# A change to a kernel

A Trainium2 kernel in Tile for eight cores. Each change is traced through the code before it is run; then its result is given, and at the end why.

## The inputs

From the reference program:

~~~python
D_MODEL = 1024
BATCH = 1
SEQ = 512
DEPTH = 2
N_EVEN = (DEPTH + 1) // 2
N_ODD = DEPTH // 2
ATTN_HEADS = 4
QK_DIM = 64
V_DIM = 2 * QK_DIM
ATTN_WIDTH = ATTN_HEADS * V_DIM
Q_BLOCK = 128
LRU_WIDTH = D_MODEL // 2
LRU_HEADS = 4
LRU_HEAD_DIM = LRU_WIDTH // LRU_HEADS
CONV_WIDTH = 4
LRU_C = 8.0
LRU_MIN_RAD = 0.9
LRU_MAX_RAD = 0.999
Q_COLS = ATTN_HEADS * 2 * QK_DIM
K_COLS = ATTN_HEADS * 2 * QK_DIM
V_COLS = ATTN_WIDTH
IN_COLS = Q_COLS + K_COLS + V_COLS + 2 * LRU_WIDTH
MIX_WIDTH = ATTN_WIDTH + LRU_WIDTH
FOURIER_GROUPS = 4
FOURIER_GROUP_DIM = D_MODEL // FOURIER_GROUPS
D_FF = -(-8 * D_MODEL // (3 * 256)) * 256
EPS = 1e-6
kernel_name = 'hybrid_diffattn_rglru_fnet_encoder'
_drawn_inputs = setup_float32
def setup_float32(seed: int = 0) -> dict:
    key = jax.random.key(0)
    ks = jax.random.split(key, 24)
    f32 = jnp.float32
    D = D_MODEL
    nrm = lambda k, shape, s: jax.random.normal(k, shape, f32) * s
    gain = lambda k, shape: 1.0 + 0.05 * jax.random.normal(k, shape, f32)
    rad2 = jax.random.uniform(ks[20], (N_EVEN, 2, LRU_WIDTH), f32,
                              LRU_MIN_RAD ** 2, LRU_MAX_RAD ** 2)
    a0 = jnp.sqrt(rad2)
    return {
        'x': jax.random.normal(ks[0], (BATCH, SEQ, D), f32),
        'ln_mix_pre': gain(ks[1], (DEPTH, D)),
        'ln_mix_post': gain(ks[2], (DEPTH, D)),
        'ln_ffn_pre': gain(ks[3], (DEPTH, D)),
        'ln_ffn_post': gain(ks[4], (DEPTH, D)),
        'w_in': nrm(ks[5], (N_EVEN, D, IN_COLS), D ** -0.5),
        'w_mix_out': nrm(ks[6], (N_EVEN, MIX_WIDTH, D), MIX_WIDTH ** -0.5),
        'lambda_q1': nrm(ks[7], (N_EVEN, QK_DIM), 0.1),
        'lambda_k1': nrm(ks[8], (N_EVEN, QK_DIM), 0.1),
        'lambda_q2': nrm(ks[9], (N_EVEN, QK_DIM), 0.1),
        'lambda_k2': nrm(ks[10], (N_EVEN, QK_DIM), 0.1),
        'attn_subln': gain(ks[11], (N_EVEN, V_DIM)),
        'conv_w': nrm(ks[12], (N_EVEN, CONV_WIDTH, LRU_WIDTH), CONV_WIDTH ** -0.5),
        'conv_b': nrm(ks[13], (N_EVEN, LRU_WIDTH), 0.01),
        'lru_w_a': nrm(ks[14], (N_EVEN, 2, LRU_HEADS, LRU_HEAD_DIM, LRU_HEAD_DIM), LRU_HEAD_DIM ** -0.5),
        'lru_b_a': nrm(ks[15], (N_EVEN, 2, LRU_WIDTH), 0.01),
        'lru_w_i': nrm(ks[16], (N_EVEN, 2, LRU_HEADS, LRU_HEAD_DIM, LRU_HEAD_DIM), LRU_HEAD_DIM ** -0.5),
        'lru_b_i': nrm(ks[17], (N_EVEN, 2, LRU_WIDTH), 0.01),
        'lru_lambda': jnp.log(a0) - jnp.log1p(-a0),
        'w_fourier_out': nrm(ks[18], (N_ODD, D, D), D ** -0.5),
        'w_ffn_gate': nrm(ks[19], (DEPTH, D, D_FF), D ** -0.5),
        'w_ffn_up': nrm(ks[21], (DEPTH, D, D_FF), D ** -0.5),
        'w_ffn_down': nrm(ks[22], (DEPTH, D_FF, D), D_FF ** -0.5),
    }
def setup_float32(seed=0):
    import zlib
    import numpy as np
    out = dict(_drawn_inputs(seed))
    spreads = {}
    factors = {'lambda_q2': 5.371,
     'lambda_k2': 26.618,
     'lru_b_a': 51.938,
     'lru_b_i': 31.575,
     'lambda_q1': 64.0,
     'lambda_k1': 64.0}
    for name, (base, spread) in spreads.items():
        noise = np.random.default_rng([zlib.crc32(name.encode()), seed]).standard_normal(out[name].shape)
        drawn = base * np.exp(spread * noise) if base else spread * noise
        out[name] = __import__('jax').numpy.asarray(drawn.astype(out[name].dtype))
    for name, factor in factors.items():
        out[name] = (out[name] * factor).astype(out[name].dtype)
    return out
def setup_inputs():
    return {k: jnp.asarray(v).astype(jnp.bfloat16) for k, v in setup_float32(0).items()}
~~~

## The kernel

This version passes the check below. Parts that the changes do not touch are left out, as marked.

~~~python
import numpy as np
import ml_dtypes
import concourse.bass as bass
from concourse import mybir
BF = mybir.dt.bfloat16
F32 = mybir.dt.float32
I16 = mybir.dt.int16
ACT = mybir.ActivationFunctionType
OP = mybir.AluOpType
GROUPS = [list(range(8))]
ALL = ("core_a", "core_b", "hbm")
def input_shard_spec():
    return {
        "w_ffn_gate": (None, None, ALL),
        "w_ffn_up": (None, None, ALL),
    }
def _bf(a):
    return np.ascontiguousarray(a).astype(ml_dtypes.bfloat16)
def _tables():
    p = np.arange(128)
    t = {}
    t["c_id"] = _bf(np.eye(128))
    per = np.zeros((8, 128, 131))
    for c in range(8):
        for m in range(128):
            per[c, 64 * (c % 2) + m % 64, m] = 1.0
        per[c, :, 128] = 8.0 * 2.0 ** (-2.0 * (c // 2 + 1))
        per[c, :, 129 + c % 2] = 1.0
    t["c_per"] = _bf(per)
    d = np.arange(256)
    ang = 2 * np.pi * ((d[:, None] * d[None, :]) % 256) / 256.0
    fd = np.stack([np.cos(ang)[0:128], -np.sin(ang)[0:128]], axis=1) / 16.0
    t["c_fd"] = _bf(fd)
    fs = np.zeros((8, 128, 4, 128))
    for c in range(8):
        s = 64 * c + np.arange(64)
        q = np.arange(4)[None, :]
        tt = 64 * (p[:, None] // 16) + 32 * (q // 2) + 2 * (p[:, None] % 16) + q % 2
        a = 2 * np.pi * ((tt[:, :, None] * s[None, None, :]) % 512) / 512.0
        fs[c, :, :, :64] = np.cos(a) / np.sqrt(512.0)
        fs[c, :, :, 64:] = np.sin(a) / np.sqrt(512.0)
    t["c_fs"] = _bf(fs)
    return t
def kernel(tc, ins, outs):
    nc = tc.nc
    with (
        tc.sbuf_pool(name="const", bufs=1) as cp,
        tc.sbuf_pool(name="wts", bufs=1) as wp,
        tc.sbuf_pool(name="work", bufs=1) as sp,
# ... lines 50 to 62 left out
def _emit(tc, nc, ins, out, cp, wp, sp, pp):
    act, ve, pe, gp = nc.scalar, nc.vector, nc.tensor, nc.gpsimd
    tab = {k: nc.inline_tensor(v, name=k) for k, v in _tables().items()}
    def bank(k, dt=F32):
        return pp.tile([128, 512] if dt == F32 else [128, 1024], dt, name=f"bk{k}", tag=f"bk{k}")
    def load(o, i):
        return nc.sync.dma_start(out=o, in_=i)
    def sload(o, i):
        return nc.gpsimd.dma_start(out=o, in_=i)
    def table(name):
        act.preload_act_table_set(name)
    def after(later, earlier):
        tc.add_manual_dep(
            later.ins,
            earlier.ins.name,
            mybir.DependencyInfo(mybir.DependencyClass.Sync, mybir.DependencyReason.DATA),
        )
    NLE, EXPS, SILU = "natural_log_exp_and_others", "exp_and_others", "silu_and_others"
    x = ins["x"]
    w_in = ins["w_in"]
    xin = [sp.tile([128, 1024], BF, name=f"xin{i}", tag=f"A{i}") for i in range(4)]
    for i in range(4):
        load(xin[i][:], x[0, 128 * i : 128 * i + 128, :])
    ident = cp.tile([128, 128], BF, name="ident")
    act.dma_start(out=ident[:], in_=tab["c_id"][:, :])
    ident = ident[:]
    rows0 = cp.tile([16, 128], BF, name="rows0")
    act.dma_start(out=rows0[:], in_=ins["ln_mix_pre"][:, :].rearrange("l (c p) -> (l c) p", p=128))
    table(NLE)
    it = sp.tile([128, 896], mybir.dt.int32, name="it", tag="pT")
    gp.iota(it[:], pattern=[[-1, 896]], base=384, channel_multiplier=1)
    wz = cp.tile([128, 512], BF, name="wz")
    ve.memset(wz[:], 0.0)
    rows = cp.tile([8, 128], BF, name="rows")
    rows2 = cp.tile([32, 128], BF, name="rows2")
    ve.memset(rows2[:], 0.0)
    eps = cp.tile([128, 1], F32, name="eps")
    ve.memset(eps[:], 1e-6)
    identf = cp.tile([128, 128], F32, name="identf")
    ones = cp.tile([128, 128], BF, name="ones")
    ve.memset(ones[:], 1.0 / 128.0)
    tiny = cp.tile([128, 1], F32, name="tiny")
    ve.memset(tiny[:], 5.5e-20)
    xr = sp.tile([128, 516], BF, name="xr")
    ve.memset(xr[:], 0.0)
    def warm(n, rhs=None, k=7):
        ps = bank(k)
        for _ in range(n):
            if rhs is None:
                pe.matmul(ps[:], wz[:, 0:128], wz[:], start=True, stop=True)
            else:
                pe.matmul(ps[:, 0 : rhs.shape[-1]], wz[:, 0:128], rhs, start=True, stop=True)
# ... lines 115 to 117 left out
    def wcol(t, start, n):
        return load(t, w_in[0, :, bass.ds(start, n)].rearrange("(k p) n -> p k n", p=128))
    wxr = wp.tile([128, 8, 128], BF, name="wxr")
    wqk = wp.tile([128, 8, 128], BF, name="wqk")
    wyg = wp.tile([128, 8, 64], BF, name="wyg")
    wv = wp.tile([128, 8, 128], BF, name="wv")
# ... lines 124 to 128 left out
    lam4 = cp.tile([128, 4, 64], BF, name="lam4")
    for k, nm in enumerate(("lambda_q1", "lambda_k1", "lambda_q2", "lambda_k2")):
        load(lam4[:, k, :], ins[nm][0:1, :].to_broadcast([128, 64]))
    per = cp.tile([128, 131], BF, name="per")
    sload(rows[0:4, :], ins["conv_w"][0, :, bass.ds(head * 128, 128)])
    for k, nm in ((7, "lru_lambda"), (5, "lru_b_a"), (6, "lru_b_i")):
        sload(
            rows[k : k + 1, :].rearrange("o (d p) -> o d p", d=2),
            ins[nm][0:1, :, bass.ds(pid * 64, 64)],
        )
    sload(rows[4:5, :], ins["conv_b"][0:1, bass.ds(head * 128, 128)])
    sload(per[:], tab["c_per"][bass.ds(pid, 1), :, :].rearrange("o p c -> (o p) c"))
    sel = per[:, 0:128]
    wa = wp.tile([128, 2, 64], BF, name="wa")
    wi = wp.tile([128, 2, 64], BF, name="wi")
    for t, nm in ((wa, "lru_w_a"), (wi, "lru_w_i")):
        src = ins[nm][0, :, :, :, :].rearrange("d h p c -> d (h p) c")
        sload(t[:], src[:, bass.ds(head * 128, 128), bass.ds(par * 64, 64)].rearrange("d p c -> p d c"))
    sload(rows2[0:16, :], ins["ln_ffn_pre"][:, :].rearrange("l (c p) -> (l c) p", p=128))
    sload(rows2[16:17, :], ins["attn_subln"][0:1, :])
    wmo, gpost = {}, {}
    xres = [sp.tile([128, 256], BF, name=f"xres{f}") for f in range(2)]
    for l in range(2):
        for nm in ("ln_mix_post", "ln_ffn_post"):
            gpost[nm, l] = cp.tile([128, 256], BF, name=f"{nm}{l}")
    def load_xres(f, k):
        load(xres[f][32 * k : 32 * k + 32, :], x[0, bass.ds(pid * 64 + 32 * f, 32), 256 * k : 256 * k + 256])
    def load_gpost(nm, l, k):
        load(
            gpost[nm, l][32 * k : 32 * k + 32, :],
            ins[nm][l : l + 1, 256 * k : 256 * k + 256].to_broadcast([32, 256]),
        )
    src = ins["w_mix_out"][0, 512:1024, :].rearrange("(p q) c -> p q c", q=4)
    for q in range(4):
        wmo[4 + q] = wp.tile([128, 1024], BF, name=f"wmo{4 + q}", tag=f"wmo{4 + q}")
        load(wmo[4 + q][:], src[:, q, :])
        load_xres(0, q)
    for h in range(4):
        wmo[h] = wp.tile([128, 1024], BF, name=f"wmo{h}", tag=f"wmo{h}")
        load(wmo[h][:], ins["w_mix_out"][0, 128 * h : 128 * h + 128, :])
        load_xres(1, h)
    wgu, wd = {}, {0: {}, 1: {}}
    paced = []
    def pace(ld, dep=None):
        if dep is not None:
            after(ld, dep)
        elif len(paced) >= 4:
            after(ld, paced[-4])
        paced.append(ld)
    GATE, UP = ("w_ffn_gate", 0), ("w_ffn_up", 384)
    def load_gu(l, which, parts, dep=None):
        if l not in wgu:
            wgu[l] = wp.tile([128, 8, 736], BF, name=f"wgu{l}")
        t = wgu[l]
        n = 2 if l == 0 else 4
        for nm, o in which:
            src = ins[nm][l, :, :].rearrange("(k p) n -> p k n", p=128)
            for c in parts:
                cs = slice(8 // n * c, 8 // n * (c + 1))
                ld = load(t[:, cs, o : o + 352], src[:, cs, :])
                if l == 1:
                    pace(ld, dep)
                elif o == 0:
                    for k in range(2):
                        load_gpost("ln_mix_post", 0, 2 * c + k)
    def copy_gu(l):
        act.activation(wgu[l][:, :, 352:384], wgu[l][:, :, 704:736], ACT.Copy)
    CH = [(t, r) for t in range(3) for r in range(8)]
    def load_down(l, chunks, tag=None, dep=None):
        gated = dep is not None
        for n, (t, r) in enumerate(chunks):
            m = 128 if t < 2 else 96
            tg = tag[n] if tag else f"wd{t}_{r}"
            pool = sp if tg[0] in "AC" else wp
            w = pool.tile([128, 1024], BF, name=f"wd{l}_{t}_{r}", tag=tg)
            ld = load(w[0:m, :], ins["w_ffn_down"][l, 352 * r + 128 * t : 352 * r + 128 * t + m, :])
            if l == 1 or gated:
                pace(ld, dep if n < 3 else None)
            wd[l][t, r] = w
    load_gu(0, (GATE, UP), range(2))
    for n, (nm, l) in enumerate((("ln_ffn_post", 0), ("ln_mix_post", 1), ("ln_ffn_post", 1))):
        for c in range(2):
            load_down(0, CH[2 * n + c : min(4, 2 * n + c + 1)])
            for k in range(2):
                load_gpost(nm, l, 2 * c + k)
    def rsqrt(o, v, scale=1.0, bias=None):
        act.activation(o, v, ACT.Ln, bias=eps[:] if bias is None else bias, scale=scale)
        return act.activation(o, o, ACT.Exp, scale=-0.5)
    hnT = [sp.tile([128, 8, 256], BF, name=f"hnT{h}", tag=f"C{h}") for h in range(2)]
    jka = sp.tile([128, 512], BF, name="jka")
    jkd = sp.tile([128, 512], BF, name="jkd")
    ssq = sp.tile([128, 2, 4], F32, name="ssq")
    r0 = sp.tile([128, 4], F32, name="r0")
    pts = [[bank(2 * h + c, BF) for c in range(2)] for h in range(2)]
    bias = cp.tile([128, 896], F32, name="bias")
    ve.scalar_tensor_tensor(bias[:], it[:], -1.0, it[:], OP.mult, OP.min)
    warm(6)
    def stats(i):
        act.activation(jka[:], xin[i][:, 0:512], ACT.Square, accum_out=ssq[:, 0, i : i + 1])
        ve.tensor_tensor_reduce(
            jkd[:], xin[i][:, 512:1024], xin[i][:, 512:1024], 1.0, 0.0, OP.mult, OP.add, ssq[:, 1, i : i + 1]
        )
    def tpose(i):
        for k in range(8):
            o = 256 * (k % 4) + 128 * (i % 2)
            pe.transpose(pts[i // 2][k // 4][:, o : o + 128], xin[i][:, 128 * k : 128 * k + 128], ident)
    cols0 = cp.tile([128, 16], F32, name="cols0")
# ... lines 236 to 266 left out
    evac(1, 3)
    def proj(w, m, ps, h):
        for k in range(8):
            pe.matmul(ps[0:m, 256 * h : 256 * h + 256], w[:, k, :], hnT[h][:, k, :], start=(k == 0), stop=(k == 7))
# ... lines 271 to 285 left out
    rB = sp.tile([128, 512], F32, name="rB", tag="xnA")
    act.activation(rB[:], ps_b[:], ACT.Copy)
    cols = cp.tile([128, 8], F32, name="cols")
    ve.tensor_copy(cols[:], pc[:, 0:8])
    cwf, cbf, lf = cols[:, 0:4], cols[:, 4:5], cols[:, 5:8]
    hb = cp.tile([128, 2], F32, name="hb")
    la = cp.tile([128, 4], F32, name="la")
    ls4 = cp.tile([128, 2], F32, name="ls4")
# ... lines 294 to 298 left out
    diag = cp.tile([128, 4, 128], BF, name="diag")
# ... lines 300 to 306 left out
    slope = cp.tile([128, 1], F32, name="slope")
# ... lines 308 to 316 left out
    rB2 = sp.tile([128, 256], F32, name="rB2")
    for h in range(2):
        act.activation(rB2[64 * h : 64 * h + 64, :], ps_b[64 * h : 64 * h + 64, 256 * h : 256 * h + 256], ACT.Copy)
    xc = sp.tile([128, 512], BF, name="xc")
    act.activation(xc[:], ps_c[:], ACT.Identity, bias=cbf)
    lt = cp.tile([128, 64], F32, name="lt")
    lv = cp.tile([128, 6], F32, name="lv")
# ... lines 324 to 331 left out
    kT = sp.tile([64, 512], BF, name="kT")
    qT = sp.tile([64, 512], BF, name="qT")
    ve.tensor_tensor(kT[:], ps_qk[64:128, :], rB[64:128, :], OP.mult)
    ve.tensor_tensor(qT[:], ps_qk[0:64, :], rB[0:64, :], OP.mult)
    mx = sp.tile([128, 4], F32, name="mx")
    sm = sp.tile([128, 4], F32, name="sm")
    pn, pex, s = {}, {}, {}
    def score(i):
        ps_s = bank(i)
        pe.matmul(ps_s[:], qT[:, 128 * i : 128 * i + 128], kT[:], start=True, stop=True)
        s[i] = sp.tile([128, 512], F32, name=f"s{i}", tag=f"s{i}")
        ve.tensor_tensor_reduce(
            s[i][:], ps_s[:], bias[:, 384 - 128 * i : 896 - 128 * i], 1.0, -3.0e38, OP.add, OP.max, mx[:, i : i + 1]
        )
    def gate(w0, w1, bk):
        ps = bank(bk)
        pe.matmul(ps[0:64, :], w0, xc[:], start=True, stop=True)
        pe.matmul(ps[64:128, :], w1, xc[:, ::-1], start=True, stop=True)
        return ps
# ... lines 351 to 353 left out
    tr = sp.tile([128, 512], F32, name="tr")
    ti = sp.tile([128, 512], F32, name="ti")
    av = sp.tile([128, 512], F32, name="av")
    th = sp.tile([128, 512], F32, name="th")
    a2 = sp.tile([128, 512], F32, name="a2")
    y = sp.tile([128, 256], F32, name="y")
    y2 = sp.tile([128, 256], F32, name="y2")
    gl = sp.tile([128, 256], F32, name="gl")
    C = [slice(0, 256), slice(256, 512)]
# ... lines 363 to 378 left out
    def softmax_exp(i):
        pex[i] = sp.tile([128, 512], BF, name=f"pe{i}")
        act.activation(
            pex[i][:], s[i][:], ACT.Exp, bias=mx[:, i : i + 1], scale=0.125, accum_out=sm[:, i : i + 1]
        )
    def softmax_norm(i):
        ve.reciprocal(sm[:, i : i + 1], sm[:, i : i + 1])
        pn[i] = sp.tile([128, 512], BF, name=f"pn{i}")
        ve.tensor_scalar(pn[i][:], pex[i][:], sm[:, i : i + 1], None, OP.mult)
# ... lines 388 to 405 left out
    v = sp.tile([128, 4, 128], BF, name="v")
    pT = sp.tile([128, 4, 512], BF, name="pT", tag="pT")
    def p_trans(i):
        pt = bank((1, 2, 3, 4)[i], BF)
        for kc in range(4):
            pe.transpose(pt[:, 128 * kc : 128 * kc + 128], pn[i][:, 128 * kc : 128 * kc + 128], ident)
        return pt
    def p_evac(i, pt):
        ve.tensor_copy(pT[:, :, 128 * i : 128 * i + 128], pt[:, 0:512].rearrange("p (k q) -> p k q", k=4))
# ... lines 415 to 442 left out
    quad = cp.tile([128, 128], F32, name="quad")
    q32 = cp.tile([128, 32], F32, name="q32")
# ... lines 445 to 454 left out
    sq = sp.tile([128, 512], F32, name="sq", tag="a2")
    hh = sp.tile([128, 512], F32, name="hh", tag="tr")
# ... lines 457 to 460 left out
    def o_mm(i):
        q = slice(128 * i, 128 * i + 128)
        for kc in range(4):
            pe.matmul(ps_o[:, q], v[:, kc, :], pT[:, kc, q], start=(kc == 0), stop=(kc == 3))
# ... lines 465 to 472 left out
    S0 = sp.tile([128, 2], F32, name="S0")
    s2 = sp.tile([128, 2], F32, name="s2_in")
# ... lines 475 to 481 left out
    hs_ = sp.tile([128, 256], F32, name="hs_", tag="ti")
    rsend = sp.tile([64, 8, 64], BF, name="rsend")
    rsf = rsend[:].rearrange("p s f -> p (s f)")
    back = hh[64:128, ::-1]
# ... lines 486 to 488 left out
        sent = eng.tensor_tensor(rsf[:, c], hs_[p, :], gl[p, :], OP.mult)
    cols2 = cp.tile([128, 32], F32, name="cols2")
    ve.tensor_copy(cols2[:], pc[:, 0:32])
    gffn = [cols2[:, 0:8], cols2[:, 8:16]]
    sg = cp.tile([128, 1], F32, name="sg")
# ... lines 494 to 496 left out
    osend = sp.tile([128, 8, 64], BF, name="osend")
    act.activation(osend[:].rearrange("p s f -> p (s f)"), ps_o[:], ACT.Copy, scale=lv[:, 4:5])
    orecv = sp.tile([128, 8, 64], BF, name="orecv")
    rrecv = sp.tile([128, 4, 64], BF, name="rrecv")
    class Exchange:
        def __init__(self, outs):
            self.block = tc.collective(replica_groups=GROUPS, shared_outs=outs, sems=len(outs))
            self.cc = self.block.__enter__()
            self.sems = list(self.cc.sems)
        def send(self, o, i, **kw):
            rs = self.sems.pop(0)
            inc = self.cc.remote_dma_broadcast_einops(o, i, remote_sem=rs, **kw)
            self.cc.wait_inc(rs, inc, acquire=[o])
            if not self.sems:
                self.block.__exit__(None, None, None)
    X = Exchange([orecv[:], rrecv[:]])
    X.send(orecv[:], osend[:], rearrange="R p S f -> S p R f")
    X.send(rrecv[:], rsend[:], rearrange="R (p q) S f -> S (R p) q f", sizes={"q": 4})
    load_down(0, CH[4:12], dep=sent)
    warm(6, k=2)
    def coltile(ps, lhsT, w, first, last):
        for k in range(4):
            i = pe.matmul(
                ps[32 * k : 32 * k + 32, 0:256], lhsT, w[:, 256 * k : 256 * k + 256], start=first, stop=last
            )
        return i
    ps_m = [bank(6), bank(7)]
    ov = orecv[:].rearrange("p (h m) f -> p h m f", m=2)
    od, osq, ps_n, on = [], [], [], []
    for f in range(2):
        fs_ = slice(32 * f, 32 * f + 32)
        od.append(sp.tile([128, 4, 32], F32, name=f"od{f}"))
        ve.tensor_tensor(od[f][:], ov[:, :, 0, fs_], ov[:, :, 1, fs_], OP.add)
        osq.append(sp.tile([128, 128], BF, name=f"osq{f}"))
        act.activation(osq[f][:], od[f][:].rearrange("p h f -> p (h f)"), ACT.Square)
        ps_n.append(bank(3 + 2 * f))
    def o_norm(f):
        pe.matmul(ps_n[f][:, 0:128], ones[:], osq[f][:], start=True, stop=True)
        orr = sp.tile([128, 128], F32, name=f"orr{f}")
        rsqrt(orr[:], ps_n[f][:, 0:128], bias=lv[:, 5:6])
        on.append(sp.tile([128, 128], BF, name=f"on{f}"))
        ve.scalar_tensor_tensor(on[f][:], od[f][:].rearrange("p h f -> p (h f)"), sg[:], orr[:], OP.mult, OP.mult)
    def w_out_r(f):
        for k in range(4):
            coltile(ps_m[f], rrecv[:, k, 32 * f : 32 * f + 32], wmo[4 + k], k == 0, False)
    def w_out_o(f):
        for k in range(4):
            coltile(ps_m[f], on[f][:, 32 * k : 32 * k + 32], wmo[k], False, k == 3)
# ... lines 545 to 550 left out
    class Row:
        def __init__(self, f, ps, g, xold, s2, name, last=False):
            self.f, self.ps, self.g, self.xold, self.s2, self.last = f, ps, g, xold, s2, last
            self.name = f"{name}{f}"
            self.S = sp.tile([128, 4], F32, name="S_" + self.name)
            self.sc = sp.tile([128, 8], F32, name="sc_" + self.name)
            self.r1 = self.sc[:, 0:1]
        def sums(self):
            self.scaled()
            self.products()
        def scaled(self):
            S, f = self.S, self.f
            self.w = w = sp.tile([128, 256], F32, name="w_" + self.name, tag=f"s{2 + f}")
            sq = (jka[:, 0:256], self.ps[:, 0:256], ACT.Square)
            if self.last:
                act.activation(*sq, accum_out=S[:, 0:1])
            ve.tensor_tensor(w[:], self.ps[:, 0:256], self.g[:], OP.mult)
            if not self.last:
                act.activation(*sq, accum_out=S[:, 0:1])
        def products(self):
            S, w = self.S, self.w
            if not self.last:
                for k, (o, m) in enumerate(((self.xold, 2.0), (w, 1.0))):
                    ve.tensor_tensor_reduce(
                        jkd[:, 0:256], w[:], o[:], m, 0.0, OP.mult, OP.add, S[:, 2 + k : 3 + k]
                    )
        def means(self):
            psr, self.psq = bank(2 + 2 * self.f), bank(3 + 2 * self.f)
            pe.matmul(psr[:, 0:1], quad[:], self.S[:, 0:1], start=True, stop=True)
            if not self.last:
                pe.matmul(self.psq[:, 0:2], quad[:], self.S[:, 2:4], start=True, stop=True)
            rsqrt(self.r1, psr[:, 0:1])
        def update(self):
            sc, r1, s2 = self.sc, self.r1, self.s2
            ve.tensor_copy(sc[:, 4:5], self.psq[:, 0:1])
            ve.scalar_tensor_tensor(sc[:, 1:2], self.psq[:, 1:2], r1, sc[:, 4:5], OP.mult, OP.add)
            rsqrt(sc[:, 3:4], sc[:, 1:2], scale=r1, bias=s2)
            self.x = sp.tile([128, 256], F32, name="xn_" + self.name, tag=f"xn{self.name[0:2]}{self.f}")
            ve.scalar_tensor_tensor(self.x[:], self.w[:], r1, self.xold[:], OP.mult, OP.add)
            ve.scalar_tensor_tensor(sc[:, 2:3], sc[:, 1:2], r1, s2, OP.mult, OP.add)
            self.hn = sp.tile([128, 256], BF, name="hn_" + self.name, tag=f"hn{self.f}")
            self.hn_op = ve.tensor_scalar(self.hn[:], self.x[:], sc[:, 3:4], None, OP.mult)
            self.s2new = sc[:, 2:3]
    def gather_T(X, rcv, row, g, l):
        f = row.f
        pt = bank(1 if f == 0 else 5, BF)
        for j in range(2):
            pe.transpose(pt[:, 128 * j : 128 * j + 128], row.hn[:, 128 * j : 128 * j + 128], ident)
        for j in range(2):
            snd = sp.tile([128, 4, 32], BF, name=f"snd{l}{f}{j}", tag=f"snd{f}{j}")
            row.sent = ve.tensor_tensor(
                snd[:],
                pt[:, 128 * j : 128 * j + 128].rearrange("p (k f) -> p k f", k=4),
                g.rearrange("p (k j) -> p j k", j=2)[:, j, :].unsqueeze(2).to_broadcast([128, 4, 32]),
                OP.mult,
            )
            X.send(rcv[j][:], snd[:], repeat="R p k f -> S p R k f")
    M = (128, 128, 96)
    def gate_up(X, l, f, rcv, g01, g2, hook):
        W = wgu[l]
        P = [(j, k) for j in range(2) for k in range(4)]
        h01 = sp.tile([128, 8, 2, 32], BF, name=f"h01_{l}{f}", tag=f"h01_{f}")
        h2 = sp.tile([128, 8, 32], BF, name=f"h2_{l}{f}", tag=f"h2_{f}")
        def mm(ps, n, o, m, first, last):
            j, k = P[n]
            return pe.matmul(ps, W[:, 2 * k + j, o : o + m], rcv[j][:, :, k, :], start=first, stop=last)
        def rows(ap):
            return ap.rearrange("p (s f) -> p s f", s=8)
        for t in range(2):
            ps = [bank(2 * t), bank(2 * t + 1)]
            O = (128 * t, 384 + 128 * t)
            for n in range(4):
                for kd in range(2):
                    i = mm(ps[kd][:, 0:256], n, O[kd], 128, n == 0, False)
                hook(t, n, i)
            for kd in range(2):
                for n in range(4, 8):
                    i = mm(ps[kd][:, 0:256], n, O[kd], 128, False, n == 7)
            hook(t, 7, i)
            sg_ = sp.tile([128, 256], F32, name=f"sg{l}{t}{f}", tag=f"s{t}")
            act.activation(sg_[:], ps[0][:, 0:256], ACT.Silu)
            ve.tensor_tensor(h01[:, :, t, :], rows(sg_[:]), rows(ps[1][:, 0:256]), OP.mult)
        a2a = "R p S f -> S p R f"
        X.send(
            g01[:].rearrange("p s t f -> p s (t f)"), h01[:].rearrange("p s t f -> p s (t f)"), rearrange=a2a
        )
        px, py = bank(4), bank(5)
        for n in range(4):
            for h in range(2):
                mm(py[64 * h : 64 * h + 64, 0:256], n + 4 * h, 640, 64, n == 0, n == 3)
        for n in range(8):
            mm(px[:, 0:256], n, 256, 128, n == 0, n == 7)
        up = sp.tile([64, 2, 256], F32, name=f"up{l}{f}", tag="y2k")
        act.activation(up[:, 0, :], py[64:128, 0:256], ACT.Copy)
        ve.tensor_tensor(up[:, 1, :], py[0:64, 0:256], up[:, 0, :], OP.add)
        sg_ = sp.tile([128, 256], F32, name=f"sg{l}2{f}", tag="th")
        act.activation(sg_[0:96, :], px[0:96, 0:256], ACT.Silu)
        ve.tensor_tensor(h2[64:96, :, :], rows(sg_[64:96, :]), rows(px[96:128, 0:256]), OP.mult)
        ve.tensor_tensor(h2[0:64, :, :], rows(sg_[0:64, :]), rows(up[:, 1, :]), OP.mult)
        X.send(g2[0:96, :, :], h2[0:96, :, :], rearrange=a2a)
        return [g01[:, :, 0, :], g01[:, :, 1, :], g2[0:96, :, :]]
    def down(l, f, hr, hook=None):
        pd = bank(6 + f)
        for n, (t, r) in enumerate(CH):
            i = coltile(pd, hr[t][:, r, :], wd[l][t, r][0 : M[t], :], n == 0, n == 23)
            if hook:
                hook(n, i)
        return pd
    wf = []
    fs = wp.tile([128, 4, 128], BF, name="fs")
    fd = wp.tile([128, 2, 256], BF, name="fd")
    def loads0(i):
        pace(load(fd[:], tab["c_fd"][:, :, :]), i)
        load_down(0, CH[12:], dep=i)
        pace(load(fs[:], tab["c_fs"][bass.ds(pid, 1), :, :, :].rearrange("o p q c -> (o p) q c")))
        for k in range(8):
            t = wp.tile([128, 1024], BF, name=f"wf{k}", tag=f"wmo{k}")
            pace(load(t[:], ins["w_fourier_out"][0, 128 * k : 128 * k + 128, :]))
            wf.append(t)
        load_gu(1, (GATE,), range(4))
        load_gu(1, (UP,), range(4))
    def loads1(i):
        load_down(1, CH[8:11], dep=i)
    def block(l, ps, g, xold, s2, name, loads, hookB):
        rcv, hid, outs = [], [], []
        for f in range(2):
            rcv.append([sp.tile([128, 8, 4, 32], BF, name=f"rcv{l}{f}{j}", tag=f"rcv{f}{j}") for j in range(2)])
            hid.append(
                (
                    sp.tile([128, 8, 2, 32], BF, name=f"g01_{l}{f}", tag=f"g01_{f}"),
                    sp.tile([128, 8, 32], BF, name=f"g2_{l}{f}", tag=f"g2_{f}"),
                )
            )
        for f in range(2):
            outs += [rcv[f][0][:], rcv[f][1][:]]
        for f in range(2):
            outs += [hid[f][0][:], hid[f][1][0:96, :, :]]
        X = Exchange(outs)
        A = Row(0, ps[0], g, xold[0], s2[0], name)
        B = Row(1, ps[1], g, xold[1], s2[1], name)
        A.sums()
        A.means()
        B.scaled()
        warm((6, 7)[l], k=0)
        A.update()
        gather_T(X, rcv[0], A, gffn[l], l)
        loads(A.sent)
        B.products()
        warm(5, k=0)
        B.means()
        B.update()
        table(SILU)
        copy_gu(l)
        def hook(t, n, i):
            if (t, n) == (0, 7):
                gather_T(X, rcv[1], B, gffn[l], l)
                if l == 1:
                    load_down(1, CH[11:], dep=B.sent)
        hA = gate_up(X, l, 0, rcv[0], *hid[0], hook)
        hB = gate_up(X, l, 1, rcv[1], *hid[1], hookB)
        table(NLE)
        pA = down(l, 0, hA)
        return A, B, pA, hB
    def after_ffn(l, A, B, pA, hB, last):
        g = gpost["ln_ffn_post", l]
        C = Row(0, pA, g, A.x, A.s2new, f"f{l}", last)
        C.sums()
        pB = down(l, 1, hB, lambda n, i: C.means() if n == (5 if last else 12) else None)
        return C, Row(1, pB, g, B.x, B.s2new, f"f{l}", last)
    fdg = [sp.tile([128, 4, 2, 256], BF, name=f"fdg{h}", tag=f"C{h}") for h in range(2)]
    gneg = cp.tile([128, 8], F32, name="gneg")
    ve.tensor_scalar(gneg[:], gmix[1], -1.0, None, OP.mult)
    scalings = []
    for k in range(8):
        dst = fdg[k // 4][:, k % 4, :, :]
        if k % 2 == 0:
            scalings.append((dst, fd[:], gmix[1][:, k : k + 1]))
        else:
            for e, g in enumerate((gmix[1], gneg)):
                scalings.append((dst[:, :, e::2], fd[:, :, e::2], g[:, k : k + 1]))
    def scale_fd(n):
        for _ in range(n):
            d, t, g = scalings.pop(0)
            ve.tensor_scalar(d, t, g, None, OP.mult)
    def hook0(t, n, i):
        if n == 3:
            scale_fd((4, 6)[t])
    A, B, pA, hB = block(0, ps_m, gpost["ln_mix_post", 0], xres, [s2[:, 0:1], s2[:, 1:2]], "m0", loads0, hook0)
    scale_fd(2)
    A, B = after_ffn(0, A, B, pA, hB, False)
    xg = [
        [sp.tile([128, 2, 2, 256], BF, name=f"xg{f}{j}", tag=f"rcv{f}{j}") for j in range(2)] for f in range(2)
    ]
    X = Exchange([xg[f][k // 2][:, k % 2, :, :] for f in range(2) for k in range(4)])
    def gather_F(row):
        for k in range(4):
            X.send(
                xg[row.f][k // 2][:, k % 2, :, :],
                row.hn[32 * k : 32 * k + 32, :],
                repeat="R (p q) c -> S (R p) q c",
                sizes={"q": 2},
            )
        return xg[row.f]
    ps_p = [bank(k) for k in range(4)]
    pqT = sp.tile([128, 8, 128], BF, name="pqT")
    fT = sp.tile([128, 8, 64], BF, name="fT")
    psfs = []
    def seq_mix(f, xg, k):
        for e in range(2):
            for q in range(2):
                i = pe.matmul(
                    ps_p[k][:, 128 * e : 128 * e + 128],
                    xg[k // 2][:, k % 2, q, 128 * e : 128 * e + 128],
                    fs[:, 2 * f + q, :],
                    start=(f == e == q == 0),
                    stop=(f == e == q == 1),
                )
        return i
    def evacuate(k, dst, ps):
        dst = dst.rearrange("p k c -> p (k c)")
        if k % 2 == 0:
            ve.tensor_copy(dst, ps)
        else:
            act.activation(dst, ps, ACT.Copy)
    def chan_mix(gq):
        if gq % 2 == 0:
            psfs.append(bank(4 + gq // 2))
        psf = psfs[-1]
        for e in range(2):
            kk = 2 * (gq % 2) + e
            for n in range(4):
                c, cs = n // 2, n % 2
                pe.matmul(
                    psf[:, 64 * kk : 64 * kk + 64],
                    fdg[gq // 2][:, 2 * (gq % 2) + c, cs, 128 * e : 128 * e + 128],
                    pqT[:, 2 * gq + c, 64 * cs : 64 * cs + 64],
                    start=(n == 0),
                    stop=(n == 3),
                )
        if gq % 2:
            evacuate(gq // 2, fT[:, 2 * gq - 2 : 2 * gq + 2, :], psf[:, 0:256])
    A.update()
    xgA = gather_F(A)
    B.sums()
    warm(3, k=4)
    B.means()
    warm(3, k=4)
    B.update()
    xgB = gather_F(B)
    for k in range(4):
        seq_mix(0, xgA, k)
    warm(3, k=4)
    for k in range(4):
        i = seq_mix(1, xgB, k)
        if k == 0:
            load_down(1, CH[:4], tag=["A0", "A1", "A2", "A3"], dep=i)
            load_down(1, CH[4:8])
        evacuate(k, pqT[:, 2 * k : 2 * k + 2, :], ps_p[k][:, 0:256])
        if k >= 2:
            chan_mix(k - 2)
    chan_mix(2)
    chan_mix(3)
    ps_f = [bank(6), bank(7)]
    for f in range(2):
        for k in range(8):
            coltile(ps_f[f], fT[:, k, 32 * f : 32 * f + 32], wf[k], k == 0, k == 7)
    A, B, pA, hB = block(
        1, ps_f, gpost["ln_mix_post", 1], [A.x, B.x], [A.s2new, B.s2new], "m1", loads1, lambda t, n, i: None
    )
    A, B = after_ffn(1, A, B, pA, hB, True)
    og = [sp.tile([128, 8, 256], BF, name=f"og{f}", tag=f"C{f}") for f in range(2)]
    K = [slice(32 * k, 32 * k + 32) for k in range(4)]
    X = Exchange([og[f][k, :, :] for f in range(2) for k in K])
    for row in (A, B):
        f = row.f
        if row is B:
            B.sums()
            B.means()
        x4 = sp.tile([128, 256], BF, name=f"x4{f}")
        ve.scalar_tensor_tensor(x4[:], row.w[:], row.r1, row.xold[:], OP.mult, OP.add)
        for k in K:
            X.send(og[f][k, :, :], x4[k, :], repeat="R p c -> S p R c")
        for k in range(4):
            (nc.scalar if row is B and k % 2 == 0 else nc.sync).dma_start(
                out=out[0, :, 256 * k : 256 * k + 256].rearrange("(r h p) c -> p r h c", h=2, p=32)[:, :, f, :],
                in_=og[f][K[k], :, :],
            )
~~~

## The check

Each version is built for the chip and then run in the instruction-level simulator with its race detector on. The run must end, and the outputs must be finite and agree with the reference within bounds. A version can fail by a data race, a semaphore race, a deadlock, NaN or inf, wrong values, a read of memory that it has not written, or a refusal by the build. The simulator fills memory that was never written with NaN and refuses most reads of bytes that still belong to an earlier tile. Tile gives a tile its slot at its first write; tiles of one tag take their slots in the order in which the code first writes them, while other ready work may be reordered; a deadlock over slots is found when the kernel is built. The race detector takes semaphore waits and drains, with what follows from them, as order. Queue order serves between TensorE's matmuls and transposes, except in the row-tile case below; on another engine it does not order a compute instruction's write after an earlier compute instruction's read, whatever the distance. It also counts as data races, when nothing orders them, two engines on one PSUM bank and 32-partition quadrant, reads included; two matmuls from different row tiles of one tiling mode into one bank and quadrant; and two Pool instructions in which different Q7 cores both read or both write the same 16 partitions, the cores being counted from each operand's start partition. A wait on an engine's compute instruction covers its earlier compute instructions. Most reads of SBUF or PSUM bytes last written under another tensor's name are refused, padding included.

## Change 1, to the kernel above

~~~diff
--- before.py
+++ after.py
@@ -13,6 +13,7 @@
     return {
         "w_ffn_gate": (None, None, ALL),
         "w_ffn_up": (None, None, ALL),
+        "w_ffn_down": (None, ALL, None),
     }
 def _bf(a):
     return np.ascontiguousarray(a).astype(ml_dtypes.bfloat16)
@@ -20,12 +21,14 @@
     p = np.arange(128)
     t = {}
     t["c_id"] = _bf(np.eye(128))
-    per = np.zeros((8, 128, 131))
+    per = np.zeros((8, 128, 196))
     for c in range(8):
         for m in range(128):
             per[c, 64 * (c % 2) + m % 64, m] = 1.0
         per[c, :, 128] = 8.0 * 2.0 ** (-2.0 * (c // 2 + 1))
         per[c, :, 129 + c % 2] = 1.0
+        for b in range(2):
+            per[c, p, 132 + 32 * b + 16 * b + p % 16] = 1.0
     t["c_per"] = _bf(per)
     d = np.arange(256)
     ang = 2 * np.pi * ((d[:, None] * d[None, :]) % 256) / 256.0
@@ -129,7 +132,7 @@
     lam4 = cp.tile([128, 4, 64], BF, name="lam4")
     for k, nm in enumerate(("lambda_q1", "lambda_k1", "lambda_q2", "lambda_k2")):
         load(lam4[:, k, :], ins[nm][0:1, :].to_broadcast([128, 64]))
-    per = cp.tile([128, 131], BF, name="per")
+    per = cp.tile([128, 196], BF, name="per")
     sload(rows[0:4, :], ins["conv_w"][0, :, bass.ds(head * 128, 128)])
     for k, nm in ((7, "lru_lambda"), (5, "lru_b_a"), (6, "lru_b_i")):
         sload(
@@ -167,7 +170,7 @@
         wmo[h] = wp.tile([128, 1024], BF, name=f"wmo{h}", tag=f"wmo{h}")
         load(wmo[h][:], ins["w_mix_out"][0, 128 * h : 128 * h + 128, :])
         load_xres(1, h)
-    wgu, wd = {}, {0: {}, 1: {}}
+    wgu, wd = {}, {}
     paced = []
     def pace(ld, dep=None):
         if dep is not None:
@@ -188,29 +191,22 @@
                 ld = load(t[:, cs, o : o + 352], src[:, cs, :])
                 if l == 1:
                     pace(ld, dep)
+                    dep = None
                 elif o == 0:
                     for k in range(2):
                         load_gpost("ln_mix_post", 0, 2 * c + k)
     def copy_gu(l):
         act.activation(wgu[l][:, :, 352:384], wgu[l][:, :, 704:736], ACT.Copy)
-    CH = [(t, r) for t in range(3) for r in range(8)]
-    def load_down(l, chunks, tag=None, dep=None):
-        gated = dep is not None
-        for n, (t, r) in enumerate(chunks):
-            m = 128 if t < 2 else 96
-            tg = tag[n] if tag else f"wd{t}_{r}"
-            pool = sp if tg[0] in "AC" else wp
-            w = pool.tile([128, 1024], BF, name=f"wd{l}_{t}_{r}", tag=tg)
-            ld = load(w[0:m, :], ins["w_ffn_down"][l, 352 * r + 128 * t : 352 * r + 128 * t + m, :])
-            if l == 1 or gated:
-                pace(ld, dep if n < 3 else None)
-            wd[l][t, r] = w
+    M = (128, 128, 96)
+    def load_down(l, t):
+        if l not in wd:
+            wd[l] = wp.tile([128, 3, 1024], BF, name=f"wd{l}")
+        return load(wd[l][0 : M[t], t, :], ins["w_ffn_down"][l, 128 * t : 128 * t + M[t], :])
     load_gu(0, (GATE, UP), range(2))
     for n, (nm, l) in enumerate((("ln_ffn_post", 0), ("ln_mix_post", 1), ("ln_ffn_post", 1))):
-        for c in range(2):
-            load_down(0, CH[2 * n + c : min(4, 2 * n + c + 1)])
-            for k in range(2):
-                load_gpost(nm, l, 2 * c + k)
+        load_down(0, n)
+        for k in range(4):
+            load_gpost(nm, l, k)
     def rsqrt(o, v, scale=1.0, bias=None):
         act.activation(o, v, ACT.Ln, bias=eps[:] if bias is None else bias, scale=scale)
         return act.activation(o, o, ACT.Exp, scale=-0.5)
@@ -512,7 +508,7 @@
     X = Exchange([orecv[:], rrecv[:]])
     X.send(orecv[:], osend[:], rearrange="R p S f -> S p R f")
     X.send(rrecv[:], rsend[:], rearrange="R (p q) S f -> S (R p) q f", sizes={"q": 4})
-    load_down(0, CH[4:12], dep=sent)
+    load_gu(1, (GATE, UP), range(4), dep=sent)
     warm(6, k=2)
     def coltile(ps, lhsT, w, first, last):
         for k in range(4):
@@ -574,12 +570,13 @@
                     ve.tensor_tensor_reduce(
                         jkd[:, 0:256], w[:], o[:], m, 0.0, OP.mult, OP.add, S[:, 2 + k : 3 + k]
                     )
-        def means(self):
-            psr, self.psq = bank(2 + 2 * self.f), bank(3 + 2 * self.f)
-            pe.matmul(psr[:, 0:1], quad[:], self.S[:, 0:1], start=True, stop=True)
+        def means(self, bk):
+            ps = bank(bk)
+            self.psq = ps[:, 256:258]
+            pe.matmul(ps[:, 0:1], quad[:], self.S[:, 0:1], start=True, stop=True)
             if not self.last:
-                pe.matmul(self.psq[:, 0:2], quad[:], self.S[:, 2:4], start=True, stop=True)
-            rsqrt(self.r1, psr[:, 0:1])
+                pe.matmul(self.psq, quad[:], self.S[:, 2:4], start=True, stop=True)
+            rsqrt(self.r1, ps[:, 0:1])
         def update(self):
             sc, r1, s2 = self.sc, self.r1, self.s2
             ve.tensor_copy(sc[:, 4:5], self.psq[:, 0:1])
@@ -605,17 +602,13 @@
                 OP.mult,
             )
             X.send(rcv[j][:], snd[:], repeat="R p k f -> S p R k f")
-    M = (128, 128, 96)
-    def gate_up(X, l, f, rcv, g01, g2, hook):
+    def gate_up(l, f, rcv, hook):
         W = wgu[l]
         P = [(j, k) for j in range(2) for k in range(4)]
-        h01 = sp.tile([128, 8, 2, 32], BF, name=f"h01_{l}{f}", tag=f"h01_{f}")
-        h2 = sp.tile([128, 8, 32], BF, name=f"h2_{l}{f}", tag=f"h2_{f}")
+        hid = sp.tile([128, 3, 256], BF, name=f"hid{l}{f}", tag=f"hid{f}")
         def mm(ps, n, o, m, first, last):
             j, k = P[n]
             return pe.matmul(ps, W[:, 2 * k + j, o : o + m], rcv[j][:, :, k, :], start=first, stop=last)
-        def rows(ap):
-            return ap.rearrange("p (s f) -> p s f", s=8)
         for t in range(2):
             ps = [bank(2 * t), bank(2 * t + 1)]
             O = (128 * t, 384 + 128 * t)
@@ -629,12 +622,8 @@
             hook(t, 7, i)
             sg_ = sp.tile([128, 256], F32, name=f"sg{l}{t}{f}", tag=f"s{t}")
             act.activation(sg_[:], ps[0][:, 0:256], ACT.Silu)
-            ve.tensor_tensor(h01[:, :, t, :], rows(sg_[:]), rows(ps[1][:, 0:256]), OP.mult)
-        a2a = "R p S f -> S p R f"
-        X.send(
-            g01[:].rearrange("p s t f -> p s (t f)"), h01[:].rearrange("p s t f -> p s (t f)"), rearrange=a2a
-        )
-        px, py = bank(4), bank(5)
+            ve.tensor_tensor(hid[:, t, :], sg_[:], ps[1][:, 0:256], OP.mult)
+        px, py = bank(0), bank(1)
         for n in range(4):
             for h in range(2):
                 mm(py[64 * h : 64 * h + 64, 0:256], n + 4 * h, 640, 64, n == 0, n == 3)
@@ -645,78 +634,89 @@
         ve.tensor_tensor(up[:, 1, :], py[0:64, 0:256], up[:, 0, :], OP.add)
         sg_ = sp.tile([128, 256], F32, name=f"sg{l}2{f}", tag="th")
         act.activation(sg_[0:96, :], px[0:96, 0:256], ACT.Silu)
-        ve.tensor_tensor(h2[64:96, :, :], rows(sg_[64:96, :]), rows(px[96:128, 0:256]), OP.mult)
-        ve.tensor_tensor(h2[0:64, :, :], rows(sg_[0:64, :]), rows(up[:, 1, :]), OP.mult)
-        X.send(g2[0:96, :, :], h2[0:96, :, :], rearrange=a2a)
-        return [g01[:, :, 0, :], g01[:, :, 1, :], g2[0:96, :, :]]
-    def down(l, f, hr, hook=None):
-        pd = bank(6 + f)
-        for n, (t, r) in enumerate(CH):
-            i = coltile(pd, hr[t][:, r, :], wd[l][t, r][0 : M[t], :], n == 0, n == 23)
-            if hook:
-                hook(n, i)
-        return pd
+        ve.tensor_tensor(hid[64:96, 2, :], sg_[64:96, :], px[96:128, 0:256], OP.mult)
+        ve.tensor_tensor(hid[0:64, 2, :], sg_[0:64, :], up[:, 1, :], OP.mult)
+        return hid
+    def down(X, l, f, hid, prt, hook):
+        snd = sp.tile([128, 4, 2, 256], BF, name=f"dsnd{l}{f}", tag=f"dsnd{f}")
+        rows = hid[:].rearrange("p t (s b q) -> p t b s q", b=2, q=16)
+        for k in range(4):
+            pd = bank(6 + k % 2)
+            for b in range(2):
+                for t in range(3):
+                    pe.matmul(
+                        pd[:, 256 * b : 256 * b + 256],
+                        rows[0 : M[t], t, b, :, :],
+                        wd[l][0 : M[t], t, 256 * k : 256 * k + 256],
+                        start=(t == 0),
+                        stop=(t == 2),
+                    )
+            act.activation(snd[:, k, 0, :], pd[:, 0:256], ACT.Copy)
+            ve.tensor_copy(snd[:, k, 1, :], pd[:, 256:512])
+            X.send(prt[:, k, :, :], snd[:, k, :, :], rearrange="R (S p) b c -> S (R p) b c")
+            hook(k)
+    def gathered_sum(prt, bk):
+        ps = bank(bk)
+        for ks in ((0, 1, 2), (3,)):
+            for b in range(2):
+                for k in ks:
+                    pe.matmul(
+                        ps[32 * k : 32 * k + 32, 0:256],
+                        per[:, 132 + 32 * b : 164 + 32 * b],
+                        prt[:, k, b, :],
+                        start=(b == 0),
+                        stop=(b == 1),
+                    )
+        return ps
     wf = []
     fs = wp.tile([128, 4, 128], BF, name="fs")
     fd = wp.tile([128, 2, 256], BF, name="fd")
     def loads0(i):
         pace(load(fd[:], tab["c_fd"][:, :, :]), i)
-        load_down(0, CH[12:], dep=i)
         pace(load(fs[:], tab["c_fs"][bass.ds(pid, 1), :, :, :].rearrange("o p q c -> (o p) q c")))
         for k in range(8):
             t = wp.tile([128, 1024], BF, name=f"wf{k}", tag=f"wmo{k}")
             pace(load(t[:], ins["w_fourier_out"][0, 128 * k : 128 * k + 128, :]))
             wf.append(t)
-        load_gu(1, (GATE,), range(4))
-        load_gu(1, (UP,), range(4))
-    def loads1(i):
-        load_down(1, CH[8:11], dep=i)
-    def block(l, ps, g, xold, s2, name, loads, hookB):
-        rcv, hid, outs = [], [], []
+        for t in range(3):
+            pace(load_down(1, t))
+    def block(l, ps, g, xold, s2, name, hookB):
+        last = l == 1
+        rcv, prt, outs = [], [], []
         for f in range(2):
             rcv.append([sp.tile([128, 8, 4, 32], BF, name=f"rcv{l}{f}{j}", tag=f"rcv{f}{j}") for j in range(2)])
-            hid.append(
-                (
-                    sp.tile([128, 8, 2, 32], BF, name=f"g01_{l}{f}", tag=f"g01_{f}"),
-                    sp.tile([128, 8, 32], BF, name=f"g2_{l}{f}", tag=f"g2_{f}"),
-                )
-            )
-        for f in range(2):
-            outs += [rcv[f][0][:], rcv[f][1][:]]
-        for f in range(2):
-            outs += [hid[f][0][:], hid[f][1][0:96, :, :]]
+            prt.append(sp.tile([128, 4, 2, 256], BF, name=f"prt{l}{f}", tag=f"prt{f}"))
+            outs += [rcv[f][0][:], rcv[f][1][:]] + [prt[f][:, k, :, :] for k in range(4)]
         X = Exchange(outs)
         A = Row(0, ps[0], g, xold[0], s2[0], name)
         B = Row(1, ps[1], g, xold[1], s2[1], name)
         A.sums()
-        A.means()
+        A.means(2)
         B.scaled()
         warm((6, 7)[l], k=0)
         A.update()
         gather_T(X, rcv[0], A, gffn[l], l)
-        loads(A.sent)
+        if not last:
+            loads0(A.sent)
         B.products()
         warm(5, k=0)
-        B.means()
+        B.means(4)
         B.update()
         table(SILU)
         copy_gu(l)
         def hook(t, n, i):
             if (t, n) == (0, 7):
                 gather_T(X, rcv[1], B, gffn[l], l)
-                if l == 1:
-                    load_down(1, CH[11:], dep=B.sent)
-        hA = gate_up(X, l, 0, rcv[0], *hid[0], hook)
-        hB = gate_up(X, l, 1, rcv[1], *hid[1], hookB)
+        down(X, l, 0, gate_up(l, 0, rcv[0], hook), prt[0], lambda k: None)
+        hid = gate_up(l, 1, rcv[1], hookB)
         table(NLE)
-        pA = down(l, 0, hA)
-        return A, B, pA, hB
-    def after_ffn(l, A, B, pA, hB, last):
         g = gpost["ln_ffn_post", l]
-        C = Row(0, pA, g, A.x, A.s2new, f"f{l}", last)
+        C = Row(0, gathered_sum(prt[0], 4), g, A.x, A.s2new, f"f{l}", last)
         C.sums()
-        pB = down(l, 1, hB, lambda n, i: C.means() if n == (5 if last else 12) else None)
-        return C, Row(1, pB, g, B.x, B.s2new, f"f{l}", last)
+        down(X, l, 1, hid, prt[1], lambda k: C.means(5) if k == 1 else None)
+        def second():
+            return Row(1, gathered_sum(prt[1], 6), g, B.x, B.s2new, f"f{l}", last)
+        return C, second
     fdg = [sp.tile([128, 4, 2, 256], BF, name=f"fdg{h}", tag=f"C{h}") for h in range(2)]
     gneg = cp.tile([128, 8], F32, name="gneg")
     ve.tensor_scalar(gneg[:], gmix[1], -1.0, None, OP.mult)
@@ -735,9 +735,8 @@
     def hook0(t, n, i):
         if n == 3:
             scale_fd((4, 6)[t])
-    A, B, pA, hB = block(0, ps_m, gpost["ln_mix_post", 0], xres, [s2[:, 0:1], s2[:, 1:2]], "m0", loads0, hook0)
+    A, second = block(0, ps_m, gpost["ln_mix_post", 0], xres, [s2[:, 0:1], s2[:, 1:2]], "m0", hook0)
     scale_fd(2)
-    A, B = after_ffn(0, A, B, pA, hB, False)
     xg = [
         [sp.tile([128, 2, 2, 256], BF, name=f"xg{f}{j}", tag=f"rcv{f}{j}") for j in range(2)] for f in range(2)
     ]
@@ -791,20 +790,19 @@
             evacuate(gq // 2, fT[:, 2 * gq - 2 : 2 * gq + 2, :], psf[:, 0:256])
     A.update()
     xgA = gather_F(A)
+    warm(7, k=5)
+    B = second()
     B.sums()
-    warm(3, k=4)
-    B.means()
-    warm(3, k=4)
+    warm(3, k=5)
+    B.means(7)
+    warm(3, k=5)
     B.update()
     xgB = gather_F(B)
     for k in range(4):
         seq_mix(0, xgA, k)
-    warm(3, k=4)
+    warm(3, k=5)
     for k in range(4):
-        i = seq_mix(1, xgB, k)
-        if k == 0:
-            load_down(1, CH[:4], tag=["A0", "A1", "A2", "A3"], dep=i)
-            load_down(1, CH[4:8])
+        seq_mix(1, xgB, k)
         evacuate(k, pqT[:, 2 * k : 2 * k + 2, :], ps_p[k][:, 0:256])
         if k >= 2:
             chan_mix(k - 2)
@@ -814,24 +812,26 @@
     for f in range(2):
         for k in range(8):
             coltile(ps_f[f], fT[:, k, 32 * f : 32 * f + 32], wf[k], k == 0, k == 7)
-    A, B, pA, hB = block(
-        1, ps_f, gpost["ln_mix_post", 1], [A.x, B.x], [A.s2new, B.s2new], "m1", loads1, lambda t, n, i: None
+    A, second = block(
+        1, ps_f, gpost["ln_mix_post", 1], [A.x, B.x], [A.s2new, B.s2new], "m1", lambda t, n, i: None
     )
-    A, B = after_ffn(1, A, B, pA, hB, True)
     og = [sp.tile([128, 8, 256], BF, name=f"og{f}", tag=f"C{f}") for f in range(2)]
     K = [slice(32 * k, 32 * k + 32) for k in range(4)]
     X = Exchange([og[f][k, :, :] for f in range(2) for k in K])
-    for row in (A, B):
-        f = row.f
-        if row is B:
-            B.sums()
-            B.means()
+    for f in range(2):
+        if f == 0:
+            row = A
+        else:
+            warm(7, k=5)
+            row = second()
+            row.sums()
+            row.means(7)
         x4 = sp.tile([128, 256], BF, name=f"x4{f}")
         ve.scalar_tensor_tensor(x4[:], row.w[:], row.r1, row.xold[:], OP.mult, OP.add)
         for k in K:
             X.send(og[f][k, :, :], x4[k, :], repeat="R p c -> S p R c")
         for k in range(4):
-            (nc.scalar if row is B and k % 2 == 0 else nc.sync).dma_start(
+            (nc.scalar if f == 1 and k % 2 == 0 else nc.sync).dma_start(
                 out=out[0, :, 256 * k : 256 * k + 256].rearrange("(r h p) c -> p r h c", h=2, p=32)[:, :, f, :],
                 in_=og[f][K[k], :, :],
             )
~~~

### Trace

1. Hunks in order. (a) `input_shard_spec` shards `w_ffn_down` on its middle axis. (b) `c_per` and the tile `per` widen from 131 to 196 columns, and ones are written at `132 + 32*b + 16*b + p%16`. (c) `wd` becomes one [128,3,1024] tile per layer, and the old `wd{t}_{r}` and `A*` uses go. (d) `load_gu(1,…)` moves up behind `sent`. (e) `means(bk)` puts both statistics in one bank. (f) `gate_up` fills one `hid` tile and moves px/py to banks 0 and 1. (g) `down` makes partial sums in banks 6/7, sends them into `prt`, and `gathered_sum` adds them. (h) `block` declares 12 outs and returns `second`. (i) The warm-up and means banks change in the middle part and the tail.

2. Shard and weight load. D_FF is 11·256 = 2816, and 2816/8 = 352. `load_down` reads rows 0..127, 128..255 and 256..351 with M = (128,128,96), so it ends exactly at 352. The gate and up columns are sharded by the same `ALL` and used as 352 local columns, so the contraction matches per core. For t=2 only partitions 0..95 of `wd[l]` are written. The matmul takes `wd[l][0 : M[t], t, …]`, so the unwritten 96..127 are not read.

3. Does `hid` hold the right rows? `hid[:, t, :]` for t=0,1 covers gate columns 0..255. For t=2, px takes W columns 256..383, which are gate 256..351 plus the copied up 320..351. py takes 640..703, which is up 256..319, in two halves of four n. `hid[0:64,2]` uses `up[:,1]`, and `hid[64:96,2]` uses px[96:128]. The product is up·silu(gate) for 256..351. The contraction reads `rows[0 : M[t], t, b, :, :]`, so rows 96..127 stay unread.

4. Token layout. A `hid` column is 32s + j, since the rhs is `rcv[j][:, :, k, :]` of shape [128,8,32]. The split `(s b q)` with b=2, q=16 gives j = 16b+q. The stationary operand is [M,8,16], steps 32 and 1, so 128 columns; the pd partition is 16s+q. Two free dims on the stationary side are new. The SBUF page describes an operand as partition dim 0 plus element steps along the partition, which this pattern obeys. Whether the builder accepts the shape is not printed. The moving operands already carry two free dims against a flat 256-column output.

5. First trip k=0: bank 6, b=0 has t=0 (start), 1, 2 (stop) in columns 0..255. Then b=1 starts in columns 256..511 of the same bank. Does the second start spoil the first group? The Trainium skill's PSUM page says the first-matmul flag clears written bits, not data, and the b=0 group has finished adding. The data stay. Middle trip k=1 uses bank 7. Trip k=2 returns to bank 6 after the ScalarE and VectorE reads of k=0; k=3 ends in bank 7. Those two reads are on one bank from two engines, but of one tile, which Tile serializes by bank.

6. Exchange. `"R (S p) b c -> S (R p) b c"`: 128 partitions with S=8 give p=16, so p is inferable without `sizes`. Destination S gets source partitions 16S..16S+15 at its partitions 16R..16R+15. All 128 partitions of `prt[:,k,:,:]` are filled by eight senders. A source varying by S appears in `osend`, and a target `(R p)` appears in `rrecv`; here both are on partitions.

7. Semaphores. `outs` per f is 2 + 4, so 12 in all. Sends: A's gather 2, B's gather 2 (hook at t=0, n=7), down f=0 4, down f=1 4, making 12; the list empties at the last and the block exits. The listing of outs is f by f, while sends interleave. Could a semaphore belong to the wrong tile? `send` pops a semaphore and passes `o` itself to `wait_inc(rs, inc, acquire=[o])`, so pairing follows the send. Every core runs the same order.

8. `gathered_sum`. For b=0 the lhsT is columns 132..163, with ones at 132 + p%16. For b=1 it is 164..195, with ones at 180 + p%16, at most 195 < 196. Output partition is 32k+16b+q, the sum over R of `prt[16R+q,k,b,:]`. Each k has its own quadrant, started at b=0 and stopped at b=1, so starts clear only their own quadrant. All use the full 128 rows, so they are column tiles of one row tile. The result is token 16b+q, columns 256k.., just the layout `Row` had from `coltile`. `per` is fully loaded by `sload(per[:], …)` from the widened table.

9. `means`: `ps[:,0:1]`, then `ps[:,256:258]`, each a single matmul with start and stop; the second clears bits only. `self.psq` is now an access pattern, and `self.psq[:, 0:1]` in `update` slices it. The ScalarE Ln and the VectorE copy touch one bank of one tile, so Tile orders them.

10. Bank tags by hand. Layer 0: A.ps 6, B.ps 7; A.means 2, warm 0, A's transpose 1, B.means 4, B's transpose 5. `gate_up` uses 0..3, then 0 and 1. `down` f=0 takes 6 and 7, whose last readers are A.scaled and B.scaled, both earlier. Next come `gathered_sum` 4 (B.update is past) and C.means 5 at k==1, after C.sums.
Then A.update reads bank 5 before `warm(7, k=5)`. `second` uses 6 and B.means 7, after the pd copies. `ps_p` was named early, but no other tile of tags 0..3 is written before `seq_mix`. `chan_mix` takes 4 and 5, `ps_f` 6 and 7. Layer 1 repeats this, and its tail uses 5, 6, 7 likewise. No tile waits on a reader that comes after it.

11. SBUF tags. `prt{f}`, `dsnd{f}` and `hid{f}` are reused once per layer; the layer 0 readers, `gathered_sum`, the sends and `down`, precede layer 1. The `s2`/`s3` tiles: A.w ends at A.update before C.scaled; B.w ends at B.update before `second`. Space: 24 tags of 2 KiB go, while two 6 KiB tiles, 16 KiB of `dsnd`/`prt` and 3 KiB of `hid` come, so it shrinks.

12. Loads. In `load_gu` the `dep = None` makes only the first load wait on `sent`; later ones wait on `paced[-4]`, always earlier. `wgu1` and `wd1` have own slots. `loads0` still supplies `fd`, `fs` and `wf` before use. `scale_fd` runs 4+6+2 = 12, equal to 4 + 4·2 entries.

13. Numbers. Partial sums go out in bf16 and are added in fp32 by a matrix of ones, which adds rounding of the same size as other bf16 stages. ScalarE `Copy` between gate parts exists in every table set, and `table(NLE)` precedes the C statistics. Some lines, among them parts of evac and kernel, are left out and are not judged.

14. Weighing: no fault followed from the printed lines. The riskiest new access is the read of `prt` in `gathered_sum`, closed by `wait_inc(rs, inc, acquire=[o])` on the same slices. What remains open is builder acceptance of the two-dim stationary operand and the partition-split send. The forecast is a pass.

Verdict before the run: it passes the check (chance of passing: 83 in 100).

### Result

The version was refused by the build.

~~~text
AssertionError: matmul: the stationary operand (lhsT) lowers to [[768, 128], [32, 8], [1, 16]], which must be a [K, M] pattern with exactly one free dimension (got 3 dims including the partition dim); slice or rearrange lhsT so its free dims merge (the compiler back end: "RHS AP can only have one free dimension")
~~~

## Trying a fix

The message refuses a stationary operand with two free dimensions. Steps 4 and 14 named this operand and left its acceptance open. In `down`, `rows` splits the 256 columns of `hid` as `(s b q)`; fixing `b` leaves s at step 32, count 8, and q at step 1, count 16. These are `[32, 8]` and `[1, 16]`; `[768, 128]` is the partition step of 3*256 and M = 128 rows. Since 16*1 is not 32, the two cannot merge. The lhsT line `rows[0 : M[t], t, b, :, :]` set the refusal off. A repair can give each half b 128 adjacent columns in the order (s q), so that partition 16s+q, the send and `gathered_sum` stay valid. The products in `gate_up` can write that order, with no extra copy. The other new lhsT, the slice of `per`, is already contiguous.

~~~diff
--- before.py
+++ after.py
@@ -607,4 +607,14 @@
         P = [(j, k) for j in range(2) for k in range(4)]
         hid = sp.tile([128, 3, 256], BF, name=f"hid{l}{f}", tag=f"hid{f}")
+        def half(ap, b):
+            return ap.rearrange("p (s b q) -> p s b q", b=2, q=16)[:, :, b, :]
+        def product(p, t, u, w):
+            for b in range(2):
+                ve.tensor_tensor(
+                    hid[p, t, 128 * b : 128 * b + 128].rearrange("p (s q) -> p s q", q=16),
+                    half(u, b),
+                    half(w, b),
+                    OP.mult,
+                )
         def mm(ps, n, o, m, first, last):
             j, k = P[n]
@@ -623,5 +633,5 @@
             sg_ = sp.tile([128, 256], F32, name=f"sg{l}{t}{f}", tag=f"s{t}")
             act.activation(sg_[:], ps[0][:, 0:256], ACT.Silu)
-            ve.tensor_tensor(hid[:, t, :], sg_[:], ps[1][:, 0:256], OP.mult)
+            product(slice(0, 128), t, sg_[:], ps[1][:, 0:256])
         px, py = bank(0), bank(1)
         for n in range(4):
@@ -635,10 +645,9 @@
         sg_ = sp.tile([128, 256], F32, name=f"sg{l}2{f}", tag="th")
         act.activation(sg_[0:96, :], px[0:96, 0:256], ACT.Silu)
-        ve.tensor_tensor(hid[64:96, 2, :], sg_[64:96, :], px[96:128, 0:256], OP.mult)
-        ve.tensor_tensor(hid[0:64, 2, :], sg_[0:64, :], up[:, 1, :], OP.mult)
+        product(slice(64, 96), 2, sg_[64:96, :], px[96:128, 0:256])
+        product(slice(0, 64), 2, sg_[0:64, :], up[:, 1, :])
         return hid
     def down(X, l, f, hid, prt, hook):
         snd = sp.tile([128, 4, 2, 256], BF, name=f"dsnd{l}{f}", tag=f"dsnd{f}")
-        rows = hid[:].rearrange("p t (s b q) -> p t b s q", b=2, q=16)
         for k in range(4):
             pd = bank(6 + k % 2)
@@ -647,5 +656,5 @@
                     pe.matmul(
                         pd[:, 256 * b : 256 * b + 256],
-                        rows[0 : M[t], t, b, :, :],
+                        hid[0 : M[t], t, 128 * b : 128 * b + 128],
                         wd[l][0 : M[t], t, 256 * k : 256 * k + 256],
                         start=(t == 0),
~~~

Each stationary operand becomes 128 adjacent columns, one free dimension, and its column 16s+q still holds token 16b+q of core s. The products now run as two VectorE instructions each, with two free dimensions per operand, like the replaced `h01` writes. No tile grows and no semaphore count moves. The refusal came while the first layer was being built, so a later fault, such as the partition-split send, may still show; that is the main risk against a pass. Chance of passing: 80 in 100.

The patched version passed the check.

The run confirms that one run of 128 columns is accepted as lhsT and that the results stay within bounds, though the patched version was not run on a chip. The patch cures the fault for the check and keeps the whole change. It gives up instruction count: the four products of one `gate_up` call become eight VectorE instructions. The hunks passed together, so none is proven alone.

## Why change 1 failed

The rule that decides the case comes from the build's message: a matmul's lhsT must be a [K, M] pattern with exactly one free dimension once its dims are merged. In the kernel before the change, `down` took `hr[t][:, r, :]`, which has one free dimension, so that line kept the rule. The order of the columns inside `hid` was free, as long as the products in `gate_up` and the reads in `down` agreed on it.

On a chip. The build refuses this version, so no program exists and nothing reaches a chip.

The trace in hindsight. Step 4 reached the place. It derived "[M,8,16], steps 32 and 1" and called two free dims on the stationary side new. It then leaned on the SBUF page's general operand layout and on moving operands that "already carry two free dims". A moving operand gives no licence to a stationary one. Step 14 listed acceptance as open yet forecast a pass.

The printed code gave warning: earlier stationary operands such as `W[:, 2 * k + j, o : o + m]`, `rrecv[:, k, 32 * f : 32 * f + 32]` and `hr[t][:, r, :]` have one free dimension. The Trainium skill's TensorE page also speaks of one step between weight columns, though it gives that as a condition of fast weight load.

Step 12 is wrong in a detail. After the first `load_gu(1, …)` load, the second to fourth get no wait from `pace`, since `len(paced) >= 4` is still false. That is harmless here, because `wgu1` has its own slot, and the patched version passed with it.

To carry over. When a change slices or rearranges a matmul's lhsT, write out its step and count pairs and check that the free dims merge into one. If a column permutation is needed, see whether the instruction that writes the tile can store its columns in the order that the matmul reads.
